# A change to a kernel

A Trainium2 kernel in raw Bass. Each change is traced through the code before it is run; then its result is given, and at the end why.

## The inputs

From the reference program:

~~~python
D_MODEL = 2048
BATCH = 1
SEQ = 256
DEPTH = 1
MEM_LEN = 256
MLA_HEADS = 8
MLA_NOPE_DIM = 128
MLA_ROPE_DIM = 64
MLA_QK_DIM = MLA_NOPE_DIM + MLA_ROPE_DIM
MLA_V_DIM = 128
MLA_Q_RANK = 512
MLA_KV_RANK = 256
SB_HEADS = 8
SB_HEAD_DIM = 128
MLA_OUT = MLA_HEADS * MLA_V_DIM
SB_OUT = SB_HEADS * SB_HEAD_DIM
D_MIX = MLA_OUT + SB_OUT
IN_SPLITS = (MLA_Q_RANK,
             MLA_Q_RANK + MLA_KV_RANK,
             MLA_Q_RANK + MLA_KV_RANK + MLA_ROPE_DIM,
             MLA_Q_RANK + MLA_KV_RANK + MLA_ROPE_DIM + SB_OUT,
             MLA_Q_RANK + MLA_KV_RANK + MLA_ROPE_DIM + 2 * SB_OUT)
IN_COLS = MLA_Q_RANK + MLA_KV_RANK + MLA_ROPE_DIM + 3 * SB_OUT
MEM_HEADS = 4
MEM_HEAD_DIM = 128
N_GROUPS = 4
EXPERTS_PER_GROUP = 8
N_EXPERTS = N_GROUPS * EXPERTS_PER_GROUP
TOP_K = 2
D_EXPERT = 512
Q_BLOCK = 128
ROPE_THETA = 10000.0
EPS = 1e-6
kernel_name = "hymba_mla_stickbreaking_hiermoe_block"
~~~

The reference program's inputs, by name, type and shape:

~~~text
x: float32 [1, 256, 2048]
mem: float32 [1, 256, 2048]
positions: int32 [1, 256]
norm_mix: float32 [1, 2048]
w_in: float32 [1, 2048, 3904]
norm_q_lat: float32 [1, 512]
w_q_b: float32 [1, 512, 1536]
norm_kv_lat: float32 [1, 256]
w_kv_b: float32 [1, 256, 2048]
norm_mla_out: float32 [1, 1024]
norm_sb_out: float32 [1, 1024]
w_out: float32 [1, 2048, 2048]
norm_mem_x: float32 [1, 2048]
norm_mem_src: float32 [1, 2048]
w_mem_q: float32 [1, 2048, 512]
w_mem_kv: float32 [1, 2048, 1024]
w_mem_o: float32 [1, 512, 2048]
norm_ffn: float32 [1, 2048]
w_group: float32 [1, 2048, 4]
b_group: float32 [1, 4]
w_expert_router: float32 [1, 2048, 32]
b_expert: float32 [1, 32]
w_gate: float32 [1, 32, 2048, 512]
w_up: float32 [1, 32, 2048, 512]
w_down: float32 [1, 32, 512, 2048]
norm_final: float32 [2048]
~~~

## The kernel

This version passes the check below. Parts that the changes do not touch are left out, as marked.

~~~python
from contextlib import ExitStack
import concourse.bass as bass
from concourse import mybir
F32 = mybir.dt.float32
F32R = mybir.dt.float32r
I32 = mybir.dt.int32
U32 = mybir.dt.uint32
ALU = mybir.AluOpType
ACT = mybir.ActivationFunctionType
AX = mybir.AxisListType.X
P = 128
SEQ, D = 256, 2048
TT = SEQ // P
KD = D // P
Q_RANK, KV_RANK, ROPE = 512, 256, 64
HEADS, HD = 8, 128
MEM_HEADS = 4
GROUPS, PER_GROUP = 4, 8
EXPERTS = GROUPS * PER_GROUP
FE = 512
# ... lines 21 to 26 stand in the diff
SC_MLA = float(HD + ROPE) ** -0.5
SC_SB = float(HD) ** -0.5
BLK = 3 * P
RING = 4
BY_GAIN = 3
X_PARTS = 4
MIX_TURNS = [(2,), (3, 4), (5,), (6,), (7,), (), (), ()]
UK = 2
UN = 512
Q_LAT, KV_LAT, SB_Q, SB_K, SB_V, Q_PE, Q_NOPE, K_NOPE, V_MLA = 0, 1, 2, 4, 6, 8, 9, 11, 13
MEM_K, MEM_V, W_OUT, MEM_Q, MEM_O, CHUNKS = 15, 16, 17, 25, 26, 30
def chunk_tiles(c):
# ... lines 39 to 44 left out
    return MEM_HEADS if c >= MEM_O else KD
def chunk_cols(c):
    return KV_RANK + ROPE if c == KV_LAT else UN
UNITS = []
# ... lines 49 to 68 left out
SPLIT_K = dict(SPLITS)
SPLIT_BANK = []
# ... lines 71 to 76 left out
def layer(nc, x, mem, positions, norm_mix, w_in, norm_q_lat, w_q_b, norm_kv_lat, w_kv_b,
# ... lines 78 to 82 left out
    def S(name):
        if name not in sems:
            sems[name] = ctx.enter_context(nc.semaphore(name))
        return sems[name]
    with ctx:
        base = nc.sbuf_base + (-nc.sbuf_base) % 64
        at = [base]
        limit = nc.sbuf_usable_end
        def place(name, shape, dt=F32, offset=None):
            size = 4
            for s in shape[1:]:
                size *= s
            if offset is None:
                offset = at[0]
                at[0] += size + (-size) % 64
            assert offset + size <= limit, (name, offset + size, limit)
            return nc.alloc_sbuf_tensor_at(name, shape, dt, offset=offset)
        x_res = place("x_res", [P, TT, D])
        a_hi_at = at[0]
        a_hi = place("a_hi", [P, KD, SEQ], F32R)
        a_lo_at = at[0]
        a_lo = place("a_lo", [P, KD, SEQ], F32R)
        w_at = at[0]
        w_raw = place("w_raw", [P, RING, UK, UN])
        w_hi = place("w_hi", [P, RING, UK, UN], F32R)
        w_lo = place("w_lo", [P, RING, UK, UN], F32R)
        nat = place("nat", [P, 2, TT, UN])
        km_t = place("km_t", [P, MEM_HEADS, SEQ])
        v_mem = place("v_mem", [P, TT, UN])
        ident = place("ident", [P, P])
        ones = place("ones", [P, P])
        above_at = at[0]
        above = place("above", [P, P])
        sb_mask = place("sb_mask", [P, BLK])
        mla_mask_at = at[0]
        mla_mask = place("mla_mask", [P, BLK])
        before = sb_mask[:, 0:P]
        g_nat_at = at[0]
        g_nat = place("g_nat", [86, P])
        g_t = place("g_t", [P, 86])
        g_ffn = place("g_ffn", [P, KD])
        sums = place("sums", [P, 16])
# ... lines 125 to 130 stand in the diff
        rel = place("rel", [P, 2, TT])
        chunk_ss = place("chunk_ss", [P, TT, 4])
        head_ss = place("head_ss", [P, TT, 2, HEADS])
        head_junk = place("head_junk", [P, HD])
        n_iter = place("n_iter", [P, 4], I32)
        pos_i = place("pos_i", [P, TT], I32)
        e_at = at[0]
# ... lines 138 to 142 left out
        k_at = at[0]
# ... lines 144 to 146 left out
        o_at = at[0]
# ... lines 148 to 152 left out
        cq_lo = place("cq_lo", [P, 4, SEQ], F32R, offset=k_at + 4096)
        ckv_hi = place("ckv_hi", [P, 2, SEQ], F32R, offset=at[0])
        ckv_lo = place("ckv_lo", [P, 2, SEQ], F32R, offset=at[0] + 2048)
        gu = [place("gu0", [P, 2, 2, KD // 2, FE], offset=e_at),
              place("gu1", [P, 2, 2, KD // 2, FE], offset=w_at)]
        down0 = place("down0", [P, 2, D], offset=e_at + 4 * 16 * 1024)
# ... lines 159 to 164 stand in the diff
        sb_e = place("sb_e", [P, BLK])
        sb_l = place("sb_l", [P, BLK])
        sb_b = place("sb_b", [P, 2, BLK])
        sb_m = place("sb_m", [P, BLK])
        sb_a = place("sb_a", [P, BLK])
# ... lines 170 to 176 left out
        o_mem = place("o_mem", [P, TT, UN], offset=w_at + 48 * 1024)
        memo_lo = place("memo_lo", [P, MEM_HEADS, SEQ], F32R, offset=w_at + 52 * 1024)
        h_t = place("h_t", [P, 2, 4, SEQ], offset=a_hi_at + 4096)
        junk1 = place("junk1", [P, UN], offset=e_at + 40 * 1024)
        junk2 = place("junk2", [P, UN], offset=a_hi_at + 12 * 1024)
        end_at = e_at + 80 * 1024
        w_r = place("w_r", [P, KD, 36], offset=end_at)
        b_r = place("b_r", [P, 36], offset=end_at + 2304)
        rt = place("rt", [P, 800], offset=end_at + 2496)
        top_i = place("top_i", [P, 2, TT, 8], U32, offset=end_at + 5696)
        xe = place("xe", [P, KD, SLOTS], offset=end_at)
        x_slots = place("x_slots", [P, UN], offset=end_at + 2048)
        y_sb = place("y_sb", [P, UN], offset=end_at + 4096)
        comb_0 = place("comb_0", [P, TT, SLOTS], offset=g_nat_at)
        hot = place("hot", [P, TT, SLOTS], offset=g_nat_at + 256)
        hot_f = place("hot_f", [P, 2, TT, SLOTS], offset=above_at)
        turned_6 = place("turned_6", [P, TT + 1, P], offset=mla_mask_at)
        comb = place("comb", [P, TT, NJ, SLOTS], offset=end_at + 6144)
        sg = place("sg", [P, P], offset=end_at + 6144 + 1024)
        act = place("act", [P, P], offset=end_at + 6144 + 1536)
        g_fin = place("g_fin", [P, D], offset=e_at)
        squares = place("squares", [P, UN], offset=w_at)
        squares_v = place("squares_v", [P, UN], offset=w_at + 2048)
        x_gain = place("x_gain", [P, BY_GAIN, UN], offset=w_at + 4096)
        comb_t, act_t = turned_6[:, 0:TT, :], turned_6[:, TT, :]
        h_nat = place("h_nat", [P, TT, KD, P], offset=a_hi_at)
        ps = [ctx.enter_context(nc.psum_tensor(f"ps{i}", [P, 512], F32)) for i in range(8)]
        def unit_src(c, i):
            rows = slice(i * UK * P, (i + 1) * UK * P)
            def cols(w, n0, n=UN):
                return w[0, rows, n0:n0 + n].rearrange("(k p) n -> p k n", p=P)
            def headed(w, width, h0, nh, lo, hi):
                return w[0, rows, h0 * width:(h0 + nh) * width].rearrange(
                    "(k p) (h c) -> p k h c", p=P, c=width)[:, :, :, lo:hi]
            if MEM_K <= c <= MEM_V:
                return [cols(w_mem_kv, (c - MEM_K) * UN)]
# ... lines 213 to 223 left out
            if c < MEM_Q:
                q, g = divmod(c - W_OUT, 2)
                rows = slice((g * HEADS + i * UK) * P, (g * HEADS + (i + 1) * UK) * P)
# ... lines 227 to 266 left out
        SS_MEM, SS_X, SS_Q, SS_KV, SS_A, SS_B, SS_X1, SS_X2, = range(0, 16, 2)
        block = ctx.enter_context(nc.Block())
        @block.sync
        def _(sp):
            def load_small():
                for gain, r0, rows in ((norm_mem_src, 16, 16), (norm_mem_x, 32, 16),
                                       (norm_q_lat, 48, 4), (norm_kv_lat, 52, 2), (norm_mla_out, 54, 8),
                                       (norm_sb_out, 62, 8), (norm_ffn, 70, 16)):
                    sp.dma_start(g_nat[r0:r0 + rows, :], gain[0].rearrange("(k p) -> k p", p=P)
                                 ).then_inc(S("gains_loaded"), 16)
                for t in range(TT):
                    sp.dma_start(pos_i[:, t:t + 1], positions[0, t * P:(t + 1) * P].rearrange(
                        "(p a) -> p a", a=1)).then_inc(S("pos_loaded"), 16)
                sp.dma_start(g_ffn[:, :], norm_ffn[0].rearrange("(p k) -> p k", k=KD)).then_inc(
                    S("ffn_gain_loaded"), 16)
            for u, (c, i) in enumerate(UNITS):
                if u < X_PARTS:
                    cols = slice(u * D // X_PARTS, (u + 1) * D // X_PARTS)
                    sp.dma_start(x_res[:, :, cols], x[0, :, cols].rearrange("(t p) d -> p t d", p=P)
# ... lines 286 to 288 left out
                if u >= RING:
                    sp.wait_ge(S("w_split"), u - RING + 1)
                dst = w_raw[:, u % RING, :, 0:chunk_cols(c)]
                (src,) = unit_src(c, i)
                if len(src.shape) == 4:
                    for k in range(UK):
                        sp.dma_start(dst[:, k, :].rearrange("p (h c) -> p h c", h=src.shape[2]),
# ... lines 296 to 309 stand in the diff
            def load_down(e, used=None):
                wd = w_down[0, e].rearrange("(j p) d -> p j d", p=P)
                for b, dst in enumerate((down0, down1)):
                    if used is not None:
                        sp.wait_ge(S(f"down_used{b}"), used)
                    for jj in range(2):
                        sp.dma_start(dst[:, jj, :], wd[:, 2 * b + jj, :]).then_inc(
                            S(f"down_loaded{2 * b + jj}"), 16)
            sp.wait_ge(S("w_used"), START[MEM_O])
# ... lines 319 to 330 stand in the diff
            load_down(AHEAD, AHEAD)
            with sp.Fori(0, (EXPERTS - AHEAD - 1) // 2) as i:
                for m in range(2):
                    e = 2 * i + AHEAD + 1 + m
                    load_gate_up(e, (AHEAD + 1 + m) % 2, 2 * i + AHEAD + m)
                    load_down(e, 2 * i + AHEAD + 1 + m)
            sp.wait_ge(S("routed"), 1)
            total = sp.value_load(n_iter[0:1, 0:1], min_val=EXPERTS, max_val=MAX_PASSES * EXPERTS)
            with sp.If(total > EXPERTS):
                with sp.Fori(EXPERTS - 1, total - 1, EXPERTS) as before_:
                    with sp.Fori(0, EXPERTS // 2) as i:
                        for side in range(2):
                            load_gate_up(2 * i + side, side, before_ + 2 * i + side)
                            load_down(2 * i + side, before_ + 2 * i + 1 + side)
            total_1 = sp.value_load(n_iter[0:1, 1:2], min_val=EXPERTS - 1,
                                    max_val=MAX_PASSES * EXPERTS - 1)
            sp.wait_ge(S("gu_used1"), total_1)
            sp.dma_start(g_fin[:, :], norm_final.rearrange("(a d) -> a d", a=1).to_broadcast([P, D])
                         ).then_inc(S("final_gain_loaded"), 16)
            for made, need, t, f in (("final", 2, 0, 0), ("final", NJ, 0, 1), ("final_scaled", 2, 1, 0)):
                sp.wait_ge(S(made), need)
                cols = slice(f * D // 2, (f + 1) * D // 2)
                sp.dma_start(out[0, t * P:(t + 1) * P, cols], x_res[:, t, cols]).then_inc(
                    S("stored"), 16)
            sp.wait_ge(S("final"), NJ + 1)
            sp.wait_ge(S("final_scaled"), BY_GAIN)
            cols = slice(D // 2, D)
            sp.dma_start(out[0, P:2 * P, cols], x_res[:, 1, cols]).then_inc(S("stored"), 16)
            sp.wait_ge(S("stored"), 16 * 2 * TT)
        @block.tensor
        def _(pe):
            def split_turn(name, src, k_from=0, k_to=None):
                k0, kn = SPLIT0[name], SPLIT_K[name]
                for kk in range(k_from // 2, (kn if k_to is None else k_to) // 2):
# ... lines 365 to 369 left out
                    for i in range(2):
                        for t in range(TT):
                            k = 2 * kk + i
                            mm = pe.transpose(ps[SPLIT_BANK[b]][:, i * SEQ + t * P:i * SEQ + (t + 1) * P],
                                              src[:, t, k * P:(k + 1) * P], ident[:, :])
                    mm.then_inc(S("split_turned"), 1)
            def out_turn(n):
# ... lines 377 to 380 left out
                for i in range(2):
                    for t in range(TT):
                        k = 2 * p + i
                        mm = pe.transpose(ps[SPLIT_BANK[b]][:, i * SEQ + t * P:i * SEQ + (t + 1) * P],
                                          o_cat[:, t, k * P:(k + 1) * P], ident[:, :])
                mm.then_inc(S("split_turned"), 1)
            def project_units(c, units, a0=0, hi=a_hi, lo=a_lo):
                kn, n = chunk_tiles(c), chunk_cols(c)
                acc = [ps[acc_bank(c) + t] for t in range(TT)]
                for i in units:
# ... lines 391 to 394 left out
                    pe.wait_ge(S("w_split"), u + 1)
                    for j in range(UK):
                        k = i * UK + j
                        for t in range(TT):
# ... lines 399 to 403 left out
                            mm = pe.matmul(acc[t][:, 0:n], xl, wh, start=False, stop=(k == kn - 1))
                    mm.then_inc(S("w_used"), 1)
            def project(c, a0=0, hi=a_hi, lo=a_lo):
                project_units(c, range(chunk_tiles(c) // UK), a0, hi, lo)
            def turn(c):
# ... lines 409 to 413 left out
                for b in range(1 if c == KV_LAT else 2):
# ... lines 415 to 418 left out
                    for i in range(1 if c == KV_LAT else 2):
                        for t in range(TT):
                            f = 2 * b + i
                            mm = pe.transpose(bank[:, i * SEQ + t * P:i * SEQ + (t + 1) * P],
                                              nat[:, j % 2, t, f * P:(f + 1) * P], ident[:, :])
                    mm.then_inc(S("turned"), 1)
# ... lines 425 to 470 left out
            def scores(h):
# ... lines 472 to 478 left out
                for t in range(TT):
# ... lines 480 to 483 left out
                    mm = pe.matmul(o, qpe_t[po:po + ROPE, h // 2, q], kpe_t[po:po + ROPE, 0:n],
                                   start=False, stop=True)
                mm.then_inc(S("mla_scored"), 1)
# ... lines 487 to 493 left out
            def turn_probs(h):
# ... lines 495 to 497 left out
                for i in range(3):
                    mm = pe.transpose(ps[4][:, i * P:(i + 1) * P], p_mla[:, h % 2, i * P:(i + 1) * P],
                                      ident[:, :])
                mm.then_inc(S("probs_turned"), 1)
# ... lines 502 to 510 left out
            def values(h):
# ... lines 512 to 515 left out
                for m, (ready, w, v) in enumerate((("probs_copied", pt_mla, v_mla),
# ... lines 517 to 522 left out
                    mm = pe.matmul(o[:, (2 * m + 1) * P:(2 * m + 2) * P], w[:, SEQ:BLK],
                                   v[:, 1, d], start=False, stop=True)
                mm.then_inc(S("o_made"), 1)
# ... lines 526 to 529 left out
            pe.wait_ge(S("split_lo"), SPLIT0["mem"] + KD)
# ... lines 531 to 566 left out
            pe.wait_ge(S("split_lo"), SPLIT0["memx"] + KD - 4)
# ... lines 568 to 571 left out
            pe.wait_ge(S("split_lo"), SPLIT0["memx"] + KD)
# ... lines 573 to 576 left out
            def mem_scores(h):
                for t in range(TT):
                    mm = pe.matmul(ps[h][:, t * SEQ:(t + 1) * SEQ], qm_t[:, h, t * P:(t + 1) * P],
                                   km_t[:, h, :], start=True, stop=True)
                mm.then_inc(S("mem_scores"), 1)
            def mem_turn(h):
# ... lines 583 to 585 left out
                for m in range(2):
                    for t in range(TT):
                        mm = pe.transpose(ps[4 + 3 * (h % 2)][:, m * SEQ + t * P:m * SEQ + (t + 1) * P],
                                          pm[:, h % 2, t, m * P:(m + 1) * P], ident[:, :])
                mm.then_inc(S("mem_pturned"), 1)
            def mem_values(h):
                pe.wait_ge(S("mem_pt"), h + 1)
                for t in range(TT):
                    for m in range(2):
                        mm = pe.matmul(ps[5 + t][:, h * HD:(h + 1) * HD],
                                       pmt[:, h % 2, m, t * P:(t + 1) * P],
                                       v_mem[:, m, h * HD:(h + 1) * HD], start=(m == 0), stop=(m == 1))
                mm.then_inc(S("mem_o"), 1)
# ... lines 599 to 609 left out
            def router_turn(q):
                pe.wait_ge(*chunk_out(MEM_O + q))
                for b in range(2):
                    if q >= 1:
                        pe.wait_ge(S("h_copied"), 4 * q - 2 + 2 * b)
                    for i in range(2):
                        for t in range(TT):
                            k = 4 * q + 2 * b + i
                            mm = pe.transpose(ps[4 + b][:, i * SEQ + t * P:i * SEQ + (t + 1) * P],
                                              x_res[:, t, k * P:(k + 1) * P], ident[:, :])
                    mm.then_inc(S("h_turned"), 1)
            def router_logits(q):
                pe.wait_ge(S("h_copied"), 4 * q + 4)
                for i in range(4):
                    k = 4 * q + i
                    for t in range(TT):
                        mm = pe.matmul(ps[6 + t][:, 0:36], h_t[:, q % 2, i, t * P:(t + 1) * P],
                                       w_r[:, k, :], start=(k == 0), stop=(k == KD - 1))
                mm.then_inc(S("logits"), 1)
# ... lines 629 to 639 left out
            pe.wait_ge(S("chosen"), 1)
            sel = rt[:, 528:528 + TT * EXPERTS]
            pe.wait_ge(*chunk_out(CHUNKS - 1))
            pe.matmul(ps[2][:, 0:TT * EXPERTS], before, sel, start=True, stop=False)
            pe.matmul(ps[2][:, EXPERTS:TT * EXPERTS], ones[:, :], sel[:, 0:EXPERTS], start=False,
                      stop=True).then_inc(S("ranked"), 1)
            pe.matmul(ps[3][:, 0:EXPERTS], ones[:, :], sel[:, 0:EXPERTS], start=True, stop=False)
# ... lines 647 to 663 stand in the diff
                pe.wait_ge(S("slots_copied"), n + 1)
                for j in range(NJ):
# ... lines 666 to 673 stand in the diff
                        mm = pe.matmul(
                            ps[5][j * SLOTS:(j + 1) * SLOTS, 0:2 * P].rearrange(
# ... lines 676 to 681 stand in the diff
                return pe.matmul(ps[g][:, :], turned_6[rows, t, :], y_sb[rows, :], start=True, stop=True)
            def expert(n, side, loads, m=None):
                for b in range(2):
                    if m is not None:
                        if b == 0:
                            pe.wait_ge(S("y_copied"), n)
                        else:
                            pe.wait_ge(S("y_added"), TT * m + 1)
                        for g in range(NJ):
                            mm = combine(b, g)
                        mm.then_inc(S("combined"), 1)
                    if b == 0:
# ... lines 694 to 700 stand in the diff
                pe.wait_ge(S("act_ready"), n + 1)
                if m is not None:
                    pe.wait_ge(S("bank6_copied"), n)
                for t in range(TT):
                    mm = pe.transpose(ps[6][:, t * P:(t + 1) * P],
# ... lines 706 to 709 left out
                if m is not None:
                    pe.wait_ge(S("y_copied"), n)
                project_down(n)
                if m is not None:
                    pe.wait_ge(S("y_added"), TT * m + TT)
            def project_down(n):
                for b, w in enumerate((down0, down1)):
                    for jj in range(2):
                        j = 2 * b + jj
                        pe.wait_ge(S(f"down_loaded{j}"), 16 * (n + 1))
                        for g in range(NJ):
                            mm = pe.matmul(ps[7][g * SLOTS:(g + 1) * SLOTS, :],
                                           act_t[:, j * SLOTS:(j + 1) * SLOTS],
                                           w[:, jj, g * UN:(g + 1) * UN],
                                           start=(j == 0), stop=(j == NJ - 1))
                    mm.then_inc(S(f"down_used{b}"), 1)
            def last_expert(n, loads, m):
# ... lines 727 to 729 left out
                for b in range(2):
                    pe.wait_ge(*((S("y_copied"), n) if b == 0 else (S("y_added"), TT * m + 1)))
                    for g in range(NJ):
                        mm = combine(b, g)
                    mm.then_inc(S("combined"), 1)
# ... lines 735 to 743 left out
                for t in range(TT):
                    mm = pe.transpose(ps[6][:, t * P:(t + 1) * P],
# ... lines 746 to 753 left out
                for g in range(NJ):
                    rows = slice(g * SLOTS, (g + 1) * SLOTS)
                    pe.matmul(ps[g][:, :], turned_6[rows, 0, :], y_sb[rows, :], start=False,
                              stop=True).then_inc(S("last_combined"), 1)
                for g in range(NJ):
                    rows = slice(g * SLOTS, (g + 1) * SLOTS)
                    pe.matmul(ps[NJ + g][:, :], turned_6[rows, 1, :], y_sb[rows, :], start=True,
                              stop=True).then_inc(S("last_combined"), 1)
            gather(0, first=True)
            gather_turn(0)
            pe.wait_ge(S("routed"), 1)
            pairs = pe.value_load(n_iter[0:1, 2:3], min_val=EXPERTS // 2 - 1,
                                  max_val=MAX_PASSES * EXPERTS // 2 - 1)
            expert(0, 0, 1)
            with pe.Fori(0, pairs) as i:
                expert(2 * i + 1, 1, i + 1, 2 * i)
                expert(2 * i + 2, 0, i + 2, 2 * i + 1)
            last_expert(2 * pairs + 1, pairs + 1, 2 * pairs)
        @block.scalar
        def _(sc):
            done = [0]
            def rounded(upto):
                for u in range(done[0], min(upto, len(UNITS))):
                    c, i = UNITS[u]
                    n = chunk_cols(c)
                    per = sum(16 * (UK if len(unit_src(*UNITS[v])[0].shape) == 4 else 1)
# ... lines 780 to 783 left out
                    sc.activation(w_hi[:, u % RING, :, 0:n], w_raw[:, u % RING, :, 0:n],
                                  ACT.Copy).then_inc(S("w_rounded"), 1)
# ... lines 786 to 794 left out
            def split_head(name, g0, used=0, a0=0, hi=a_hi, k_from=0, k_to=None):
                k0, kn = SPLIT0[name], SPLIT_K[name]
                if used:
                    sc.wait_ge(S("w_used"), used)
# ... lines 799 to 836 left out
            sc.activation(g_t[:, 0:16], ps[2][:, 0:16], ACT.Copy).then_inc(S("gains_copied"), 1)
# ... lines 838 to 842 left out
            sc.activation(g_t[:, 16:86], ps[3][:, 16:86], ACT.Copy).then_inc(S("gains_copied"), 1)
# ... lines 844 to 851 left out
            sc.wait_ge(S("rstd"), 1)
# ... lines 853 to 878 left out
            sc.wait_ge(S("rstd"), 3)
# ... lines 880 to 904 left out
            sc.wait_ge(S("rstd"), 4)
            for i in range(HEADS + 1):
                rounded(START[MEM_K] + 2 * i + RING)
                if i >= 1:
# ... lines 909 to 912 left out
                    sc.activation(pt_mla[:, :], ps[4][:, 0:BLK], ACT.Copy).then_inc(
# ... lines 914 to 961 left out
            sc.wait_ge(S("rstd"), 6)
            to_nat(MEM_Q, SS_X1)
            sc.wait_ge(S("w_used"), START[MEM_O])
            for i in range(MEM_HEADS + 1):
# ... lines 966 to 975 left out
                if i >= 1:
# ... lines 977 to 980 left out
                    sc.activation(pmt[:, h % 2].rearrange("p m t -> p (m t)"),
                                  ps[4 + 3 * (h % 2)][:, :],
                                  ACT.Copy).then_inc(S("mem_pt"), 1)
# ... lines 984 to 993 left out
            for i in (2, 3):
                sc.activation(h_t[:, 1, i, :], ps[5][:, i % 2 * SEQ:(i % 2 + 1) * SEQ], ACT.Copy,
                              scale=g_t[:, 82 + i:83 + i]).then_inc(S("h_copied"), 1)
            sc.wait_ge(S("rstd"), 7)
            sc.wait_ge(S("w_used"), len(UNITS))
            sc.wait_ge(S("logits"), 4)
            for t in range(TT):
                sc.activation(h_nat[:, t], x_res[:, t, :].rearrange("q (p k) -> q k p", k=KD), ACT.Copy,
                              scale=rstd[:, SS_X2 + t:SS_X2 + t + 1]).then_inc(S(f"h_ready{t}"), 1)
            sc.wait_ge(S("logits_ready"), 1)
            sc.activation(rt[:, 664:672], rt[:, 656:664], ACT.Exp).then_inc(S("group_exp"), 1)
            sc.wait_ge(S("second_gap"), 1)
            sc.activation(rt[:, 674:676], rt[:, 672:674], ACT.Exp).then_inc(S("second_exp"), 1)
            def slots_copy(n, first=False):
                sc.wait_ge(S("gathered"), n + 1)
                if not first:
                    sc.wait_ge(S("slots_turned"), n)
                sc.activation(x_slots[:, :], ps[4][:, :], ACT.Copy).then_inc(S("slots_copied"), 1)
            def expert(n, m=None):
                sc.wait_ge(S("gu_used1"), n + 1)
                if m is not None:
                    sc.wait_ge(S("act_ready"), n)
                sc.activation(sg[:, :], ps[5][:, 0:P], ACT.Silu).then_inc(S("silu"), 1)
                slots_copy(n + 1)
                sc.wait_ge(S("bank6_turned"), n + 1)
                if m is not None:
                    sc.wait_ge(S("combined"), TT * m + TT)
                    sc.wait_ge(S("down_used1"), n)
                sc.activation(turned_6[:, :, :], ps[6][:, 0:(TT + 1) * P].rearrange(
                    "p (t a) -> p t a", t=TT + 1), ACT.Copy).then_inc(S("bank6_copied"), 1)
                sc.wait_ge(S("down_used1"), n + 1)
                sc.activation(y_sb[:, :], ps[7][:, :], ACT.Copy).then_inc(S("y_copied"), 1)
            slots_copy(0, first=True)
# ... lines 1027 to 1040 left out
            sc.activation(turned_6[:, :, :], ps[6][:, 0:(TT + 1) * P].rearrange(
                "p (t a) -> p t a", t=TT + 1), ACT.Copy).then_inc(S("bank6_copied"), 1)
            sc.wait_ge(S("down_used1"), last + 1)
            sc.activation(y_sb[:, :], ps[7][:, :], ACT.Copy).then_inc(S("y_copied"), 1)
# ... lines 1045 to 1057 left out
            for g in range(BY_GAIN):
                sc.wait_ge(S("gain_applied"), g + 1)
                sc.activation(x_res[:, 1, g * UN:(g + 1) * UN], x_gain[:, g, :], ACT.Copy,
                              scale=rstd[:, 1:2]).then_inc(S("final_scaled"), 1)
        @block.vector
        def _(ve):
            done = [0]
            steps = [0]
            def link(ins):
                steps[0] += 1
                ins.then_inc(S("vector_step"), 1)
                ve.wait_ge(S("vector_step"), steps[0])
# ... lines 1070 to 1077 left out
            def split_rest(name, g0, a0=0, hi=a_hi, lo=a_lo, k_from=0, k_to=None):
                k0, kn = SPLIT0[name], SPLIT_K[name]
                for k in range(k_from, kn if k_to is None else k_to):
                    b, i = (k0 + k) // 2, k % 2
                    ve.wait_ge(S("split_hi"), k0 + k - i + 2)
# ... lines 1083 to 1096 left out
            def copy_turned(c):
                dst = None if c == KV_LAT else turned_dst(c)
# ... lines 1099 to 1193 left out
            for i in range(HEADS + 1):
                split_w(START[MEM_K] + 2 * i + RING)
                if i >= 1:
                    h = i - 1
                    ve.wait_ge(S("sb_later"), h + 1)
                    ve.tensor_tensor(sb_b[:, h % 2], ps[5][:, 0:BLK], sb_b[:, h % 2],
                                     ALU.add).then_inc(S("sb_summed"), 1)
                if i < HEADS:
# ... lines 1202 to 1205 left out
                    ve.scalar_tensor_tensor(out=p_mla[:, h % 2], in0=ps[0][:, 0:BLK], scalar=SC_MLA,
                                            in1=mla_mask[:, :], op0=ALU.mult, op1=ALU.add).then_inc(
# ... lines 1208 to 1222 left out
                    ve.scalar_tensor_tensor(out=sb_m[:, :], in0=ps[1][:, 0:BLK],
                                            scalar=-SC_SB, in1=sb_b[:, h % 2], op0=ALU.mult,
                                            op1=ALU.add).then_inc(S("sb_logs"), 1)
# ... lines 1226 to 1276 left out
            def x_sums(col, squares_):
                ve.wait_ge(S("x_squared"), squares_)
                ve.tensor_reduce(sums[:, col:col + TT].rearrange("p (t a) -> p t a", a=1),
                                 chunk_ss[:, :, :], AX, ALU.add).then_inc(S("sums_made"), 1)
            def memx_rests(q):
                split_rest("memx", 32, hi=a2_hi, lo=a2_lo, k_from=4 * q, k_to=4 * q + 4)
            ve.wait_ge(S("rstd"), 5)
# ... lines 1284 to 1325 left out
            def field(a, *dims):
                n = 1
                for d in dims:
                    n *= d
                v = rt[:, a:a + n]
                names = "abcd"[:len(dims)]
                if len(dims) > 1:
                    v = v.rearrange(f"p ({' '.join(names)}) -> p {' '.join(names)}",
                                    **{m: d for m, d in zip(names, dims)})
                return v
            def bc(v, *shape):
                return v.to_broadcast([P, *shape])
            lg = field(0, TT, 40)
            el, gl, gl8 = lg[:, :, 0:EXPERTS], lg[:, :, EXPERTS:36], lg[:, :, EXPERTS:40]
            gm8, em8 = field(80, TT, 8), field(96, TT, 8)
            off_group, in_group = field(112, TT, EXPERTS), field(176, TT, EXPERTS)
            tmpr = field(112, 2, TT, EXPERTS)
            row = field(240, TT, EXPERTS)
            picks = field(400, 2, TT, EXPERTS)
            sel = field(528, TT, EXPERTS)
            base_row = field(592, TT, EXPERTS)
# ... lines 1347 to 1353 stand in the diff
            ve.wait_ge(S("logits"), 4)
            ve.wait_ge(S("router_consts"), 3)
            for t in range(TT):
                ins = ve.scalar_tensor_tensor(out=lg[:, t, 0:36], in0=ps[6 + t][:, 0:36],
                                              scalar=rstd[:, SS_X2 + t:SS_X2 + t + 1],
                                              in1=b_r[:, :], op0=ALU.mult, op1=ALU.add)
# ... lines 1360 to 1365 left out
            ve.tensor_tensor(gx, gl, bc(gm8[:, :, 0:1], TT, GROUPS), ALU.subtract).then_inc(
                S("logits_ready"), 1)
            link(ins)
            link(ve.tensor_tensor(off_group, bc(group_of.rearrange("p (a e) -> p a e", a=1), TT, EXPERTS),
                                  bc(gi[:, :, 0:1], TT, EXPERTS), ALU.not_equal))
            link(ve.scalar_tensor_tensor(out=in_group, in0=off_group, scalar=-3.0e38, in1=el,
                                         op0=ALU.mult, op1=ALU.add))
# ... lines 1373 to 1378 left out
            for i in range(2):
                ins = ve.tensor_tensor(picks[:, i],
                                       bc(iota32[:, :].rearrange("p (a e) -> p a e", a=1), TT, EXPERTS),
                                       bc(ei[:, :, i:i + 1], TT, EXPERTS), ALU.is_equal)
            link(ins)
            ve.tensor_tensor(sel, picks[:, 0], picks[:, 1], ALU.add).then_inc(S("chosen"), 1)
            ve.tensor_tensor(gap.rearrange("p (t a) -> p t a", a=1), em8[:, :, 1:2], em8[:, :, 0:1],
                             ALU.subtract).then_inc(S("second_gap"), 1)
            def gates():
                ve.wait_ge(S("group_exp"), 1)
                ve.wait_ge(S("second_exp"), 1)
                link(ve.tensor_reduce(gsum, gexp, AX, ALU.add))
                link(ve.tensor_scalar(den, r2, 1.0, None, ALU.add))
# ... lines 1392 to 1401 stand in the diff
                                         in1=base_row, op0=ALU.mult, op1=ALU.add))
            flat = row.rearrange("p t e -> p (t e)").rearrange("p (a n) -> p a n", a=1)
            link(ve.tensor_tensor(tmpr.rearrange("p i t e -> p i (t e)"),
                                  picks.rearrange("p i t e -> p i (t e)"),
                                  bc(flat, 2, TT * EXPERTS), ALU.mult))
            link(ve.tensor_reduce(rel[:, :, :].rearrange("p i t -> p (i t)").rearrange(
                "p (i a) -> p i a", a=1), tmpr.rearrange("p i t e -> p (i t) e"), AX, ALU.add))
            def pick_hot(n):
                it = iota32[:, :].rearrange("p (a s) -> p a s", a=1)
                rb = rel[:, :, :].rearrange("p i t -> p (i t)").rearrange("p (i a) -> p i a", a=1)
                ve.tensor_tensor(hot_f[:, :, :, :].rearrange("p i t s -> p (i t) s"),
                                 bc(it, 2 * TT, SLOTS), bc(rb, 2 * TT, SLOTS),
                                 ALU.is_equal).then_inc(S("pick_hot"), 1)
                ve.wait_ge(S("pick_hot"), n + 1)
                ve.tensor_tensor(hot[:, :, :], hot_f[:, 0], hot_f[:, 1], ALU.add).then_inc(
                    S("hot_ready"), 1)
# ... lines 1418 to 1431 left out
            def expert(n, m=None):
# ... lines 1433 to 1438 left out
                for t in range(TT):
                    ve.scalar_tensor_tensor(
                        out=comb[:, t], in0=bc(hot_f[:, 1, t:t + 1, :], NJ, SLOTS),
                        scalar=gate_w[:, 1, t:t + 1], in1=bc(comb_0[:, t:t + 1, :], NJ, SLOTS),
                        op0=ALU.mult, op1=ALU.add).then_inc(S("comb_ready"), 1)
                ve.wait_ge(S("gathered"), n + 1)
                ve.wait_ge(S("comb_ready"), TT * (n + 1))
                ve.tensor_scalar(rel[:, :, :], rel[:, :, :], -float(SLOTS), None,
                                 ALU.add).then_inc(S("rel_moved"), 1)
# ... lines 1448 to 1470 left out
            ve.tensor_copy(n_iter[:, :], cnt[:, 0:4]).then_inc(S("routed"), 1)
# ... lines 1472 to 1486 left out
            for t in range(TT):
                ve.scalar_tensor_tensor(
                    out=comb[:, t], in0=bc(hot_f[:, 1, t:t + 1, :], NJ, SLOTS),
                    scalar=gate_w[:, 1, t:t + 1], in1=bc(comb_0[:, t:t + 1, :], NJ, SLOTS),
                    op0=ALU.mult, op1=ALU.add).then_inc(S("comb_ready"), 1)
# ... lines 1492 to 1496 left out
            for g in range(NJ):
                ve.wait_ge(S("last_combined"), NJ + g + 1)
                xs = x_res[:, 1, g * UN:(g + 1) * UN]
                ve.tensor_tensor(xs, ps[NJ + g][:, :], xs, ALU.add).then_inc(S("last_added"), 1)
            ve.wait_ge(S("final_squared"), NJ)
            ve.tensor_reduce(sums[:, 0:1], chunk_ss[:, 0, :], AX, ALU.add).then_inc(
# ... lines 1503 to 1513 left out
            ve.tensor_reduce(sums[:, 1:2], chunk_ss[:, 1, :], AX, ALU.add).then_inc(
# ... lines 1515 to 1528 left out
        def _(gp):
            steps = [0]
            def link(ins):
                steps[0] += 1
                ins.then_inc(S("gp_step"), 1)
                gp.wait_ge(S("gp_step"), steps[0])
# ... lines 1535 to 1557 left out
            def norms(cols, width, made, count):
# ... lines 1559 to 1563 left out
                ins.then_inc(S("rstd"), 1)
# ... lines 1565 to 1599 left out
            gp.wait_ge(S("rstd"), 7)
# ... lines 1601 to 1634 left out
~~~

## The check

Each version is built for the chip and then run in the instruction-level simulator with its race detector on. The run must end, and the outputs must be finite and agree with the reference within bounds. A version can fail by a data race, a semaphore race, a deadlock, NaN or inf, wrong values, a read of memory that it has not written, or a refusal by the build. The simulator fills memory that was never written with NaN and refuses most reads of bytes that still belong to an earlier tile.

## Change 1, to the kernel above

~~~diff
--- before.py
+++ after.py
@@ -21,6 +21,7 @@
 SLOTS = 32
 NJ = P // SLOTS
 MAX_PASSES = SEQ // SLOTS
+FIRST_PIECES = [(0, 2), (2, 4), (4, 8)]
 AHEAD = 3
 PASS_ROWS = EXPERTS * SLOTS
 EPS = 1e-6
@@ -125,6 +126,7 @@
         rstd = place("rstd", [P, 16])
         rope_cs = place("rope_cs", [P, 2, TT, ROPE // 2])
         small = place("small", [P, 64])
+        hot_0 = place("hot_0", [P, TT, SLOTS])
         minus_half = place("minus_half", [P, TT])
         iota32 = place("iota32", [P, SLOTS])
         gate_w = place("gate_w", [P, 2, TT])
@@ -159,6 +161,7 @@
         down1 = place("down1", [P, 2, D], offset=a_lo_at)
         a2_hi = place("a2_hi", [P, KD, SEQ], F32R, offset=e_at)
         a2_lo = place("a2_lo", [P, KD, SEQ], F32R, offset=e_at + 16 * 1024)
+        print("e_at",e_at-base,"end_at",e_at+81920-base,"at",at[0]-base,"limit",limit-base)
         at[0] -= (Q_RANK + KV_RANK + ROPE) * TT * 4
         p_mla = place("p_mla", [P, 2, BLK])
         pt_mla = place("pt_mla", [P, BLK])
@@ -296,14 +299,15 @@
                                      src[:, k]).then_inc(S(f"w_loaded{u % RING}"), 16)
                 else:
                     sp.dma_start(dst, src).then_inc(S(f"w_loaded{u % RING}"), 16)
-            def load_gate_up(e, side, used=None, halves=(0, 1)):
+            def load_gate_up(e, side, used=None, halves=(0, 1), sides=(0, 1)):
                 wg = w_gate[0, e].rearrange("(p k) f -> p (k f)", k=KD)
                 wu = w_up[0, e].rearrange("(p k) f -> p (k f)", k=KD)
                 half = KD // 2 * FE
                 for b in halves:
                     if used is not None:
                         sp.wait_ge(S(f"gu_used{b}"), used)
-                    for m, w in enumerate((wg, wu)):
+                    for m in sides:
+                        w = (wg, wu)[m]
                         sp.dma_start(gu[side][:, b, m].rearrange("p k f -> p (k f)"),
                                      w[:, b * half:(b + 1) * half]).then_inc(
                                          S(f"gu_loaded{side}{b}"), 16)
@@ -319,12 +323,22 @@
             sp.wait_ge(S("mem_scores"), MEM_HEADS)
             load_gate_up(0, 0)
             load_down(0)
+            sp.wait_ge(S("w_split"), len(UNITS))
+            load_gate_up(1, 1, halves=(0,), sides=(0,))
             sp.wait_ge(S("w_used"), len(UNITS))
-            sp.wait_ge(S("w_split"), len(UNITS))
-            load_gate_up(1, 1)
-            for e in range(2, AHEAD):
-                load_gate_up(e, e % 2, e - 1)
-                load_down(e - 1, e - 1)
+            load_gate_up(1, 1, halves=(0,), sides=(1,))
+            load_gate_up(1, 1, halves=(1,))
+            for n, (k0, k1) in enumerate(FIRST_PIECES):
+                if k1 < KD // 2:
+                    sp.wait_ge(S("first_used"), n + 1)
+                else:
+                    sp.wait_ge(S("gu_used0"), 1)
+                for m, w in enumerate((w_gate, w_up)):
+                    sp.dma_start(gu[0][:, 0, m, k0:k1, :].rearrange("p k f -> p (k f)"),
+                                 w[0, 2].rearrange("(p k) f -> p (k f)", k=KD)[:, k0 * FE:k1 * FE]
+                                 ).then_inc(S("gu_loaded00"), 16)
+            load_gate_up(2, 0, 1, halves=(1,))
+            load_down(1, 1)
             load_gate_up(AHEAD, AHEAD % 2, AHEAD - 1, halves=(0,))
             load_down(AHEAD - 1, AHEAD - 1)
             load_gate_up(AHEAD, AHEAD % 2, AHEAD - 1, halves=(1,))
@@ -647,17 +661,22 @@
             pe.matmul(ps[3][:, 0:EXPERTS], ones[:, :], sel[:, EXPERTS:TT * EXPERTS], start=False,
                       stop=True).then_inc(S("counted"), 1)
             def gather(n, first=False):
-                pe.wait_ge(S("hot_ready"), n + 1)
                 if first:
                     pe.wait_ge(S("h_copied"), 16)
                 else:
+                    pe.wait_ge(S("hot_ready"), n + 1)
                     pe.wait_ge(S("xe_ready"), n)
                 for t in range(TT):
                     if first:
-                        pe.wait_ge(S(f"h_ready{t}"), 1)
+                        pe.wait_ge(S("hot_0_ready"), t + 1)
                     for g in range(NJ):
-                        mm = pe.matmul(ps[4][g * SLOTS:(g + 1) * SLOTS, :], hot[:, t, :],
-                                       h_nat[:, t, 4 * g:4 * g + 4, :].rearrange("p k d -> p (k d)"),
+                        if first:
+                            h, rows = hot_0[:, t, :], x_res[:, t, :].rearrange(
+                                "q (p k) -> q k p", k=KD)[:, 4 * g:4 * g + 4, :]
+                        else:
+                            h, rows = hot[:, t, :], h_nat[:, t, 4 * g:4 * g + 4, :].rearrange(
+                                "p k d -> p (k d)")
+                        mm = pe.matmul(ps[4][g * SLOTS:(g + 1) * SLOTS, :], h, rows,
                                        start=(t == 0), stop=(t == TT - 1))
                 mm.then_inc(S("gathered"), 1)
             def gather_turn(n):
@@ -666,8 +685,9 @@
                     mm = pe.transpose(ps[4][:, j * P:(j + 1) * P], x_slots[:, j * P:(j + 1) * P],
                                       ident[:, :])
                 mm.then_inc(S("slots_turned"), 1)
-            def gate_up(b, side, loads):
-                pe.wait_ge(S(f"gu_loaded{side}{b}"), 32 * loads)
+            def gate_up(b, side, loads, first=False):
+                more = 32 * (len(FIRST_PIECES) - 1) if side == 0 and b == 0 and not first else 0
+                pe.wait_ge(S(f"gu_loaded{side}{b}"), 32 * loads + more)
                 for kk in range(KD // 2):
                     k = b * (KD // 2) + kk
                     for j in range(NJ):
@@ -676,6 +696,8 @@
                                 "s (m f) -> s m f", m=2),
                             xe[:, k, :], gu[side][:, b, :, kk, j * P:(j + 1) * P],
                             start=(k == 0), stop=(k == KD - 1))
+                    if first and k + 1 in (FIRST_PIECES[0][1], FIRST_PIECES[1][1]):
+                        mm.then_inc(S("first_used"), 1)
                 mm.then_inc(S(f"gu_used{b}"), 1)
             def combine(t, g):
                 rows = slice(g * SLOTS, (g + 1) * SLOTS)
@@ -694,7 +716,10 @@
                         pe.wait_ge(S("xe_ready"), n + 1)
                         if m is not None:
                             pe.wait_ge(S("act_ready"), n)
-                    gate_up(b, side, loads)
+                    gate_up(b, side, loads, first=m is None)
+                if m is None:
+                    for t in range(TT):
+                        pe.wait_ge(S(f"h_ready{t}"), 1)
                 gather(n + 1)
                 gather_turn(n + 1)
                 pe.wait_ge(S("comb_ready"), TT * (n + 1))
@@ -1347,7 +1372,7 @@
             gx, gexp = field(656, TT, GROUPS), field(664, TT, GROUPS)
             gap, r2 = field(672, TT), field(674, TT)
             gsum, den = field(676, TT, 1), field(678, TT)
-            cnt = field(704, 8)
+            cnt, sel_rstd = field(704, 8), field(684, TT)
             group_of, row0 = field(712, EXPERTS), field(744, EXPERTS)
             gi, ei = top_i[:, 0], top_i[:, 1]
             ve.wait_ge(S("rstd"), 7)
@@ -1392,10 +1417,17 @@
                 link(ve.tensor_tensor(den, den, gsum.rearrange("p t a -> p (t a)"), ALU.mult))
                 link(ve.reciprocal(gate_w[:, 0, :], den))
                 link(ve.tensor_tensor(gate_w[:, 1, :], gate_w[:, 0, :], r2, ALU.mult))
+            ve.wait_ge(S("chosen"), 1)
+            link(ve.tensor_tensor(sel_rstd, sel[:, :, 0:1].rearrange("p t a -> p (t a)"),
+                                  rstd[:, SS_X2:SS_X2 + TT], ALU.mult))
             ve.wait_ge(S("ranked"), 1)
             rank = ps[2][:, 0:TT * EXPERTS].rearrange("p (t e) -> p t e", t=TT)
             r0 = row0.rearrange("p (a e) -> p a e", a=1)
-            ve.tensor_tensor(base_row, rank, bc(r0, TT, EXPERTS), ALU.add)
+            link(ve.tensor_tensor(base_row, rank, bc(r0, TT, EXPERTS), ALU.add))
+            for t in range(TT):
+                ve.tensor_scalar(hot_0[:, t, :], iota32[:, :], base_row[:, t, 0:1],
+                                 sel_rstd[:, t:t + 1], ALU.is_equal, ALU.mult).then_inc(
+                                     S("hot_0_ready"), 1)
             link(ve.tensor_scalar(row, rank, -(SLOTS - 1) / 2.0, 1.0 / SLOTS, ALU.add, ALU.mult))
             link(ve.tensor_scalar(row, row, magic, -magic, ALU.add, ALU.add))
             link(ve.scalar_tensor_tensor(out=row, in0=row, scalar=float(SLOTS * EXPERTS - SLOTS),
~~~

### Trace

1. The diff in order.
 - `FIRST_PIECES` is three k ranges: 0-2, 2-4, 4-8.
 - `hot_0` [P,2,32] is a new 256-byte SBUF tile, and a `print` is added.
 - `load_gate_up` gains `sides`.
 - The sync stream splits the load of expert 1 (gu1) and cuts half 0 of expert 2 (gu0) into pieces, with the new semaphore `first_used`.
 - `gather(0)` reads `hot_0` and `x_res` instead of `hot` and `h_nat`. It waits on `hot_0_ready` instead of `hot_ready` and `h_ready`.
 - `gate_up` gains `first`, a larger `gu_loaded00` count and increments of `first_used`. `expert(0)` waits on `h_ready` before `gather(1)`.
 - The vector stream adds `sel_rstd` (rt columns 684-685), links `base_row` and writes `hot_0`.

2. Space. The tiles printed before `e_at` add up as follows.
 - `x_res`, `a_hi`, `a_lo`: 49152. The three `w_` rings: 49152. `nat`, `km_t`, `v_mem`: 16384. This gives 114688.
 - `ident`, `ones`, `above` and the two masks: 4608, giving 119296.
 - `g_nat` 512, `g_t` 384, `g_ffn` 64, `sums` 64: 120320.
 - `rstd` to `pos_i`: 1984, giving 122304. With `hot_0` this is 122560.
 - `end_at` is 204480 past base, and `act` ends 8192 later at 212672.
 The Trainium skill gives about 208 KiB usable, 212992 bytes. That leaves 320 bytes less whatever `nc.sbuf_base` is. The base and the tiles in the omitted lines are not printed, so the sum is tight but shows no overflow.

3. Early load into gu1. Does `load_gate_up(1, 1, halves=(0,), sides=(0,))` overwrite live weights? `gu1[:,0,0]` is 8*512*4 = 16384 bytes from `w_at`, which is exactly `w_raw`. Ring reuse in the same stream already treats `w_split` as the release of a `w_raw` slot, and `sp.wait_ge(S("w_split"), len(UNITS))` precedes the DMA. Side 1 of half 0 lands on `w_hi` and half 1 on `w_lo` through `v_mem`; both follow `w_used` at `len(UNITS)`. The suspicion closes.

4. Piecewise load into gu0. In `gate_up(0, 0, 1, first=True)` `first_used` rises after k=1 and k=3, and `gu_used0` after k=7. For b=1, k+1 runs from 9 to 16, so neither 2 nor 4 recurs. Piece 0 waits for 1, piece 1 for 2, piece 2 for `gu_used0` at 1. Matmuls finish in program order, so each released range has been read.

 Counts on `gu_loaded00`: expert 0 brings 32, the six pieces bring 96, total 128. `expert(2)` has loads=2 and waits for 64+64 = 128. A middle trip, expert 4, waits for 96+64 = 160, which is 128 plus 32. Expert 0 waits for 32 before any piece can be issued. Side 1 keeps `more` at 0, with 16+16 on `gu_loaded10`. The counts agree, and no wait is circular.

5. Operands of `gather(0)`. The stationary operand `hot_0[:, t, :]` is 32 columns. The moving operand is `x_res` as [128,4,128] with steps 1 and 16, in the same (k, p) order as `h_nat`. The output is the flat [32,512] of `ps[4]`. Element counts agree at 512; whether the builder asks for equal ranks is not shown. `x_res` is final after `chunk_out(CHUNKS - 1)`. The next additions to it follow `combined`, which the same PE queue raises later.

6. Values of `hot_0`. For a token that chose expert 0, the later `row` adds a term that depends on rank/32 to `base_row`, so for ranks below 32 the two agree. For ranks of 32 and more `base_row` matches no slot in `iota32`, if `row0[0]` is 0 (its writer is left out). Tokens that did not choose expert 0 get factor 0 from `sel`. The factor `rstd[:, SS_X2 + t]` replaces the scale in `h_nat`. Both pointer scalars are fp32, and `base_row` and `sel_rstd` pass through `link` before being read. The values look right.

7. The dropped wait. `gather(0)` no longer has `pe.wait_ge(S("hot_ready"), n + 1)`. What else hung on it? The event `gathered` releases `slots_copy(0, first=True)` on the scalar engine, whose only wait is `sc.wait_ge(S("gathered"), n + 1)`. It then writes `x_slots`.
 - `x_slots` lies at `end_at + 2048` through `end_at + 4096`.
 - `rt` lies at `end_at + 2496` through `end_at + 5696`, so `x_slots` covers rt columns 0 to 399.
 - `row = field(240, ...)` covers bytes `end_at + 3456` to 3712, and `tmpr = field(112, 2, TT, EXPERTS)` covers 2944 to 3456. Both are inside `x_slots`.

8. Who uses those columns after `hot_0_ready`? The vector stream issues the two `hot_0` instructions, and only then writes `row` three times, writes `tmpr` from `picks` and `row`, and reduces `tmpr` into `rel`. `hot_ready` came after all of that, since `pick_hot` compares against `rel`. In the old code this ordered the row arithmetic before `gather(0)` and so before the `x_slots` write.

 Now the chain is `hot_0_ready` at 2, eight matmuls, `gathered` at 1, ACT writes `x_slots`. Could another wait restore the order? On PE, the waits before the gather are `h_copied`, `chosen` and `chunk_out`, all raised before the row steps. On ACT, the last waits before `slots_copy(0)` are `second_gap` and `gathered`; the `slots_copy` definition and its call are printed and carry nothing else. `second_gap` is also raised before the row steps. Nothing orders the ACT write against the vector reads and writes of `row` and `tmpr`.

9. Remaining places. `gather(1)` still waits for `hot_ready` at 2 and now for both `h_ready` semaphores, so `h_nat` is covered. `y_sb` overlays rt from column 400, but it is written after `down_used1`. That lies past the PE wait for `comb_ready`, which follows the gate arithmetic. Columns 684-685 overlap no printed field.

10. Forecast. The tight space sum and the rank of the moving operand stay open without a printed line against them. The fault that follows from printed lines is the unordered pair in step 8: the scalar engine's `x_slots` write and the vector engine's `row` and `tmpr` accesses on the same SBUF bytes. It is a missing order on every schedule, so the race detector should report it ahead of any wrong number.

Verdict before the run: it fails with a data race (chance of passing: 6 in 100).

### Result

The version failed with a data race.

~~~text
RaceCondition: Single-core race (core 0)
WRITE(x_slots_126) without proper synchronization with prior op READ(rt_123) which is DVE instruction #447, but this WRITE is only synchronized with DVE instructions through #443.
Prior Instruction I-5829 : DVE TensorTensor wait:S[vector_step]>=68 out=[dt.float32@rt_123_set+112:[[800, 128], [1, 128]]] in=[dt.float32@rt_123_set+400:[[800, 128], [1, 128]], dt.float32@rt_123_set+240:[[800, 128], [0, 2], [1, 64]]] op=AluOpType.mult  update:S[vector_step]++1
Current Instruction I-4857 : ACT Activation wait:S[gathered]>=1 out=[dt.float32@x_slots_126_set:[[512, 128], [1, 512]]] in=[dt.float32@ps4_set:[[512, 128], [1, 512]], 0, 1, 0] func=ActivationFunctionType.Copy  update:S[slots_copied]++1
~~~

## Trying a fix

Steps 7 and 8 found it: DVE #447 multiplies `picks` at `rt` column 400 by `row` at 240 into `tmpr` at 112, while ACT's `gathered>=1` covers DVE only through #443. `slots_copy(0, first=True)` must wait for `hot_ready`; there PE keeps its early gather.

~~~diff
--- before.py
+++ after.py
@@ -1031,4 +1031,6 @@
             sc.activation(rt[:, 674:676], rt[:, 672:674], ACT.Exp).then_inc(S("second_exp"), 1)
             def slots_copy(n, first=False):
+                if first:
+                    sc.wait_ge(S("hot_ready"), 1)
                 sc.wait_ge(S("gathered"), n + 1)
                 if not first:
~~~

`hot_ready` at 1 follows the linked `row`, `tmpr` and `rel` steps, so the first `x_slots` write regains the order it had. Later PE work inherits it through `slots_copied`. The wait adds no cycle: the old `gather(0)` needed the same count before any slot was copied. The next `hot_ready` increment follows the counted one on the vector queue. Left are faults that the race hid: early loads over left-out overlays, values, or counts. Chance of passing: 83 in 100.

The patched version passed the check.

The run confirms that ordering the first `x_slots` write after `hot_ready` clears the race; the patched version was not run on a chip. It cures the fault and keeps the early `gather(0)`. It gives up part of the overlap: the slot copy, and through it the turn, again wait for `hot_ready`. The same wait in `gather(0)` would mend it too, but hold back the matmuls.

## Why change 1 failed

The deciding rule is the one the race detector applies: a write needs an order after earlier reads of the same bytes, whatever tile name each access uses. Before the change, PE's wait for `hot_ready` ahead of the first gather supplied it, since `gathered`, and so the scalar engine's copy, could only follow.

A chip is exposed too: the Trainium skill's architecture page calls unsynced concurrent access by independent engines a real hazard. Not run there.

The trace in hindsight. The forecast was right, and steps 7 and 8 decided it. The recounts of `gu_loaded00` in step 4 (32 + 96 = 128; 160 at expert 4) hold. The patched version keeps `hot_0`, its place in SBUF and the strided `x_res` operand, so its pass settles for this check the open doubts of steps 2 and 5. Step 6 rested on the unseen writer of `row0`, and step 5 on left-out lines for when `x_res` is next altered; the pass agrees with both, in the simulator.

To carry over. When a change lets the first trip of a stage start on an earlier semaphore, follow its completion semaphore to every engine it releases, and check which bytes, overlaid ones included, those engines read or write against work that the old wait kept earlier.
